# A change to a kernel

A Trainium2 kernel in raw Bass. Each change is traced through the code before it is run; then its result is given, and at the end why.

## The inputs

From the reference program:

~~~python
D_MODEL = 1024
BATCH = 1
SEQ = 1024
DEPTH = 1
HEAD_A = 64
N_HEADS_A = 8
C_A = N_HEADS_A * HEAD_A
R_DECAY = 64
R_ICLR = 64
R_VRES = 32
GN_EPS = HEAD_A * 1e-5
C_B = 512
CONV_W = 3
C_C = 512
POOL_WINDOWS = (2, 4, 8, 16)
N_POOL_GROUPS = 4
G_C = C_C // N_POOL_GROUPS
N_BRANCH = 3
BRANCH_W = 512
NORM_EPS = 1e-6
N_RWKV_IN = 4 * C_A + R_DECAY + R_ICLR
N_CONV_IN = 4 * C_B
N_POOL_IN = 2 * C_C
N_GATE_IN = N_BRANCH * D_MODEL
N_IN = N_RWKV_IN + N_CONV_IN + N_POOL_IN + N_GATE_IN
HEAD_DIM = 64
ATTN_HEADS = 8
ATTN_KV_HEADS = 2
ATTN_GROUP = ATTN_HEADS // ATTN_KV_HEADS
RET_HEADS = 8
ATTN_WIDTH = ATTN_HEADS * HEAD_DIM
KV_WIDTH = ATTN_KV_HEADS * HEAD_DIM
RET_WIDTH = RET_HEADS * HEAD_DIM
MIX_WIDTH = ATTN_WIDTH + RET_WIDTH
IN_PROJ = ATTN_WIDTH + 2 * KV_WIDTH + 4 * RET_WIDTH
WINDOW = 128
BLOCK = 128
RET_CHUNK = 128
ROPE_THETA = 10000.0
D_FF = -(-8 * D_MODEL // (3 * 256)) * 256
EPS = 1e-6
NEG_INF = -1e30
_drawn_inputs = setup_inputs
def setup_inputs(seed=0):
    out = dict(first_inputs(seed))
    for name, value in second_inputs(seed + 1).items():
        if name != "x":
            out[name + "_2"] = value
    return out
def setup_inputs(seed=0):
    import zlib
    import numpy as np
    out = dict(_drawn_inputs(seed))
    spreads = {}
    factors = {'rwkv_w_up': 8.0,
     'rwkv_a0': 3.438,
     'rwkv_gn_b': 6.503,
     'attn_norm_w_2': 4.329,
     'q_norm_w_2': 8.0,
     'k_norm_w_2': 8.0,
     'attn_sink_2': 8.0,
     'ret_norm_w_2': 8.0,
     'ffn_norm_w_2': 5.326}
    for name, (base, spread) in spreads.items():
        noise = np.random.default_rng([zlib.crc32(name.encode()), seed]).standard_normal(out[name].shape)
        drawn = base * np.exp(spread * noise) if base else spread * noise
        out[name] = __import__('jax').numpy.asarray(drawn.astype(out[name].dtype))
    for name, factor in factors.items():
        out[name] = (out[name] * factor).astype(out[name].dtype)
    return out
~~~

## The kernel

This version passes the check below. Parts that the changes do not touch are left out, as marked.

~~~python
from contextlib import ExitStack
import numpy as np
import concourse.bass as bass
from concourse import mybir
F32 = mybir.dt.float32
F32R = mybir.dt.float32r
ALU = mybir.AluOpType
ACT = mybir.ActivationFunctionType
AX_X = mybir.AxisListType.X
P = 128
D = 1024
S = 1024
HS = 512
# ... lines 14 to 18 left out
T_R, T_K, T_V, T_Z, T_WA = 0, 4, 8, 12, 16
# ... lines 20 to 28 left out
V_KA2, V_KA1, V_A0H, V_PSH = 95, 99, 103, 107
V_RETH = 111
V_ALL = 116
C_ID, C_TRI, C_MASK, C_BO, C_HS, C_ONE, C_INV, C_PW = 0, 128, 258, 386, 514, 516, 518, 582
# ... lines 33 to 58 left out
def tensor_tensor(out, in0, in1, op):
    return lambda e: e.tensor_tensor(out, in0, in1, op), (68 + 1.04 * cols(out), 148 + (165 if op == ALU.pow else 2.12) * cols(out))
def tensor_scalar(out, in0, s1, s2, op0, op1=None):
    if op1 is None:
        return lambda e: e.tensor_scalar(out, in0, s1, s2, op0), (68 + 1.04 * cols(out), 60 + 1.05 * cols(out))
    return lambda e: e.tensor_scalar(out, in0, s1, s2, op0, op1), (68 + 1.04 * cols(out), 60 + 1.05 * cols(out))
def scalar_tensor_tensor(out, in0, scalar, in1, op0, op1):
    return (lambda e: e.scalar_tensor_tensor(out=out, in0=in0, scalar=scalar, in1=in1, op0=op0, op1=op1),
            (128 + 1.04 * cols(out), 0))
# ... lines 68 to 71 left out
def tensor_copy(out, in_):
    return lambda e: e.tensor_copy(out, in_), (68 + 0.52 * cols(out), 60 + 3.4 * cols(out))
# ... lines 74 to 77 left out
def activation(out, in_, func, **kw):
    return lambda e: e.activation(out, in_, func, **kw), (120 + 0.84 * cols(out), 0)
def matmul(out, lhsT, rhs, **kw):
    if lhsT.dtype == F32R:
        t = max(0.417 * cols(rhs), 59 if cols(lhsT) <= 64 else 107)
    else:
        t = max(1.667 * cols(rhs), 107 if cols(lhsT) <= 64 else 214)
    return lambda e: e.matmul(out, lhsT, rhs, **kw), (t + 3, 0)
def transpose(out, in_, ident=None):
    if ident is None:
        return lambda e: e.transpose(out, in_), (68 + 1.04 * cols(out), 0)
    return lambda e: e.transpose(out, in_, ident), (109, 0)
def dma_start(out, in_):
    return lambda e: e.dma_start(out, in_), (500, 0)
class Lane:
    def __init__(self, sem, used, times, head, which=0):
        self.sem = sem
# ... lines 95 to 97 left out
        self.which = which
        self.count = 0
        self.code = []
        self.passed = {}
        self.clock = 0.0
# ... lines 103 to 112 left out
    def wait(self, *tokens):
        for t in tokens:
# ... lines 115 to 120 left out
            if self.passed.get(id(sem), 0) < value:
# ... lines 122 to 124 left out
        self.clock = max(self.clock, self.due(tokens) + HOP) + op[1][self.which]
    def do(self, op, *tokens):
        self.wait(*tokens)
        self.spend(op, tokens)
        self.count += 1
        self.code.append((op[0], self.sem, 1))
        self.times[id(self.sem), self.count] = self.clock
        return (self.sem, self.count)
# ... lines 133 to 136 left out
    def dma(self, slot, out, in_, *tokens):
# ... lines 138 to 143 left out
        self.times[id(slot.sem), slot.n] = self.clock + 2000 + int(np.prod(out.shape)) * 4 / 200
# ... lines 145 to 147 left out
    def at(self, op, *tokens):
        while self.early(tokens):
            yield
        return self.do(op, *tokens)
    def dma_at(self, slot, out, in_, *tokens):
        while self.early(tokens):
            yield
        return self.dma(slot, out, in_, *tokens)
    def play(self, e):
        for fn, sem, value in self.code:
# ... lines 158 to 163 left out
class Slot:
    def __init__(self, t, sem=None):
        self.t = t
        self.sem = sem
        self.n = 0
        self.home = None
        self.after = []
    def done(self, *tokens):
        self.after = list(tokens)
        if self.home is not None:
            self.home.free.append(self)
class Ring:
    def __init__(self, slots):
        self.free = []
# ... lines 178 to 182 left out
    def take(self):
        while not self.free:
            yield
        return self.free.pop(0)
def pause(n):
    for _ in range(n):
        yield
def build(nc, io, scratch="Internal"):
    ctx = ExitStack()
    def sem(name):
        return ctx.enter_context(nc.semaphore(name))
# ... lines 194 to 199 left out
    sp = Lane(sem("sp"), used, times, pe)
# ... lines 201 to 203 left out
    def sb(name, shape, dt=F32):
        n = int(np.prod(shape[1:])) * 4
        t = nc.alloc_sbuf_tensor_at(name, list(shape), dt, offset=mem["at"])
        mem["at"] += (n + 31) // 32 * 32
        assert mem["at"] <= 229344, (name, mem["at"])
        return t
    def ring(name, n, shape, dt=F32, dma=False):
        return Ring([Slot(sb(f"{name}{i}", shape, dt), sem(f"{name}{i}s") if dma else None) for i in range(n)])
# ... lines 212 to 215 left out
    ps_side = Ring([Slot(b) for b in banks[2:5]])
    ps_z = [Slot(b) for b in banks[5:8]]
    def now():
        return [(x.sem, x.count) for x in (pe, act, dve, pool)]
    mixd = dram("mixd", [16, P, S])
    yd = dram("yd", [12, P, S])
# ... lines 222 to 225 left out
    d2 = dram("d2", [8, 2, 16, 32, 32])
    vec = sb("vec", [P, V_ALL])
    cst = sb("cst", [P, C_ALL])
# ... lines 229 to 234 left out
    ident = cst[:, C_ID:C_ID + P]
    raw = ring("raw", 2, [P, 1024], dma=True)
    whl = Ring([Slot((sb(f"wh{i}", [P, 1024], F32R), sb(f"wl{i}", [P, 1024], F32R))) for i in range(2)])
    cslot = Slot(None, sem("cs"))
    units = {}
    def loader(plan, landed):
        for key, src in plan:
# ... lines 242 to 245 left out
        for key, src in plan:
# ... lines 247 to 258 left out
        while key not in units:
# ... lines 260 to 276 left out
    xsl = [Slot(None, sem(f"xs{h}")) for h in range(2)]
# ... lines 278 to 307 left out
    def norm(h, src, t_src, w0, dst, buf, t_free):
# ... lines 309 to 317 left out
        b, t1 = yield from rstd(acct, tk, msqt, rstt)
        toks = []
        for k in range(KT):
# ... lines 321 to 323 left out
            th = yield from act.at(activation(dst[0][:, k, :], nrm[:, k, :], ACT.Copy), t)
            tl = (yield from pool.at(tensor_tensor(dst[1][:, k, :], nrm[:, k, :], dst[0][:, k, :].bitcast(F32),
# ... lines 326 to 331 left out
    t_v = dve.do(tensor_scalar(vec[:, V_KA2:V_KA2 + 4], vec[:, V_KA:V_KA + 4], 0.5, None, ALU.mult), t_c)
    t_v = dve.do(tensor_scalar(vec[:, V_KA1:V_KA1 + 4], vec[:, V_KA:V_KA + 4], -0.5, 1.0, ALU.mult, ALU.add))
    t_v = dve.do(tensor_scalar(vec[:, V_A0H:V_A0H + 4], vec[:, V_A0:V_A0 + 4], 0.5, None, ALU.mult))
    t_v = dve.do(tensor_scalar(vec[:, V_PSH:V_PSH + 4], vec[:, V_PS:V_PS + 4], 0.5, None, ALU.mult))
    t_v = dve.do(tensor_scalar(vec[:, V_RETH:V_RETH + 4], vec[:, V_RET:V_RET + 4], 0.5, None, ALU.mult))
    streams = []
# ... lines 338 to 352 left out
    def start():
        for h in range(2):
            xtok[h] = yield from norm(
                h, lambda k, h=h: xs[:, k, HS * h:HS * h + HS], lambda k, h=h: t_x[h], V_PRE, xn[h],
                (sq, acc, msq, rst, sq), [None] if h == 0 else [(pe.sem, pe.count), (act.sem, act.count), (pool.sem, pool.count)])
# ... lines 358 to 369 left out
    t_start = now()
    mem["at"] = phase_base + 2 * 4096 + 2 * 8192
    st = ring("st", 5, [P, 1040], dma=True)
    for s in st.free:
        s.after = [pool.do(memset(s.t[:, 0:16], 0.0), t_start)] + t_start
    wdad = sb("wdad", [P, S])
    tok_mix = {}
    tok_y = {}
    tok_g = {}
    def in_group(n, h, w, wt):
        b = yield from ps_main.take()
        hi, lo = w.t
# ... lines 382 to 389 left out
    def mix_tile(n, w, wt):
# ... lines 391 to 393 left out
        rt = raws.t
        for h in range(2):
            b, t = yield from in_group(n, h, w, wt)
            ta = act.do(activation(rt[:, 16 + HS * h:16 + HS * h + HS], b.t[:, :], ACT.Copy), t, raws.after)
            b.done(ta)
        w.done(t)
        tp = pool.do(tensor_tensor(dif.t[:, 16:16 + S], rt[:, 15:15 + S], rt[:, 16:16 + S], ALU.subtract),
                     ta, raws.after, dif.after)
# ... lines 402 to 407 stand in the diff
            tok_mix[n] = td
        else:
            tok_mix[n] = store(dif, mixd[n], dif.t[:, 16:16 + S], td)
    def conv_tiles(i, ws):
        c = yield from st.take()
# ... lines 413 to 420 left out
        for h in range(2):
            b, t = yield from in_group(T_CU + i, h, w, wt)
            td = dve.do(tensor_tensor(cu.t[:, 16 + HS * h:16 + HS * h + HS], b.t[:, :],
# ... lines 424 to 429 left out
        ta = act.do(activation(y.t[:, 16:16 + S], cu.t[:, 16:16 + S], ACT.Copy, scale=cv[2]), td, t_c, y.after)
# ... lines 431 to 434 left out
        ty = ta
# ... lines 436 to 445 left out
        tz = yield from silu_tiles(T_CZ + i, w, wt, sz)
        td = dve.do(scalar_tensor_tensor(out=y.t[:, 16:16 + S], in0=y.t[:, 16:16 + S], scalar=0.5,
# ... lines 448 to 450 left out
    def silu_tiles(n, w, wt, sz):
        for h in range(2):
# ... lines 453 to 455 left out
            td = dve.do(scalar_tensor_tensor(out=v, in0=v, scalar=1.0, in1=b.t[:, :],
# ... lines 457 to 460 left out
    def pool_tiles(i):
# ... lines 462 to 471 left out
        for m in range(i + 1):
            o = s1 if m % 2 == 0 else s2
            tl = dve.do(tensor_tensor(
# ... lines 475 to 480 left out
        t1 = dve.do(tensor_tensor(o.t[:, 16:32], a.t[:, 16:32], iv, ALU.mult), tl, t_c, o.after)
        t1 = dve.do(tensor_tensor(o.t[:, 16:32], o.t[:, 16:32], u.t[:, 16:32], ALU.subtract), t1)
        t2 = dve.do(scalar_tensor_tensor(
# ... lines 484 to 489 left out
        tz = yield from silu_tiles(T_PZ + i, w, wt, sz)
        for h in range(2):
# ... lines 492 to 496 left out
            td = dve.do(scalar_tensor_tensor(
# ... lines 498 to 502 left out
    def gate_tile(n, w, wt):
# ... lines 504 to 507 left out
                        t, g.after)
            b.done(ta)
        w.done(t)
        tok_g[n] = store(g, gd[n], g.t[:, 16:16 + S], ta)
    def phase1():
# ... lines 513 to 519 stand in the diff
        for i in range(4):
            yield from pool_tiles(i)
        for i in range(24):
            w, wt = yield from weight(("in", T_G + i))
            yield from gate_tile(i, w, wt)
    NSEG = 8
    rkv = Slot((sb("rr", [P, 4, 128]), sb("rk", [P, 4, 128]), sb("rv", [P, 4, 192])), sem("rkvs"))
    rz = Slot(sb("rz", [P, 4, 128]), sem("rzs"))
    tw = sb("tw", [65, 128])
    lam = sb("lam", [P, 512])
    at = sb("at", [P, 4, 128])
    ep = sb("ep", [P, 4, 2, 65])
    en = sb("en", [P, 4, 2, 65])
    kk = sb("kk", [P, 4, 128])
    tmp = sb("tmp", [P, 4, 128])
    kp = sb("kp", [P, 4, 128])
# ... lines 536 to 566 stand in the diff
              dve.do(memset(tt[32:64, :, 0:32], 0.0), t_start),
              dve.do(memset(sc[64:128, :], 1.0), t_start),
              pool.do(memset(rkv.t[2][:, :, 0:64], 0.0), t_start),
# ... lines 570 to 621 stand in the diff
            te = (yield from pe.at(matmul(b.t[:, 130 * i:130 * i + 130], lam[:, P * i:P * i + P],
                                               cst[:, C_TRI:C_TRI + 130], start=True, stop=True), t, b.after))
        b2 = yield from ps_side.take()
        for i in range(2):
# ... lines 626 to 679 stand in the diff
                bb = yield from ps_side.take()
                for ii in range(2):
                    i = 2 * half + ii
                    for c in range(2):
                        q = P * (2 * ii + c)
# ... lines 685 to 738 stand in the diff
            na = j // 4 + 1
            w = 31 - j
            o = tml[:, 0:na * w].rearrange("p (a i) -> p a i", a=na)
            colj = ttl.t[:, 0:na, j:j + 1].to_broadcast([P, na, w])
            rowj = ltl.t[:, j, j + 1:32].unsqueeze(1).to_broadcast([P, na, w])
# ... lines 744 to 784 stand in the diff
            for i in range(4):
                pe.quiet(matmul(z1.t[:, P * i:P * i + P], ar[:, i, c, :], sbd[:, i, :],
                                                      start=(i == 0), stop=False, skip_group_check=True), rdy, stt, z1.after)
            for h in range(8):
# ... lines 789 to 805 stand in the diff
                    z3.t[q:q + 64, 64 * (h // 2):64 * (h // 2) + 64], bkt[:, c, 64 * h:64 * h + 64],
                    wv[:, c, 64 * h:64 * h + 64], start=True, stop=True), t, z3.after))
            for h in range(8):
# ... lines 809 to 815 stand in the diff
                cc = slice(64 * q, 64 * q + 64)
                t1 = (yield from dve.at(tensor_tensor(
                    stm[r, :, :], z3.t[r, 0:256].rearrange("p (i v) -> p i v", i=4), sbd[r, :, cc], ALU.add), ts, stt))
                new.append(t1)
            z3.after = list(new)
# ... lines 821 to 884 stand in the diff
    done_rwkv = []
    def wait_rwkv():
        while "rwkv" not in flags:
            yield
# ... lines 889 to 895 stand in the diff
    def fresh(slot, tokens):
        slot.after = list(tokens)
        return slot
    yh = [sb(f"y{x}", [P, 12, HS], F32R) for x in "hl"]
    mh = [sb(f"m{x}", [P, KT, HS], F32R) for x in "hl"]
    gring = Ring([fresh(Slot(sb(f"gr{i}", [P, 3, HS]), sem(f"gr{i}s")), t_p1) for i in range(2)])
# ... lines 902 to 908 left out
    xrs = [Slot(sb("xr0", [P, KT, HS]), sem("xr0s"))]
# ... lines 910 to 912 left out
    xrs.append(Slot(sb("xr1", [P, KT, HS]), sem("xr1s")))
# ... lines 914 to 920 left out
    tok_m = {}
    tok_out = {}
    tok_x1 = {}
    def y_load(h, free):
        for q in (4, 7, 10, 1):
# ... lines 926 to 932 stand in the diff
                tb = yield from pool.at(tensor_tensor(yh[1][:, i, :], s.t[:, j, :], yh[0][:, i, :].bitcast(F32), ALU.subtract), ta, free)
                tok_yh[h, i] = [ta, tb]
                yield
            s.done(ta, tb)
# ... lines 937 to 947 left out
    def proj(h):
        held = {}
        idx = 0
        for n in range(KT):
            m = t = None
            for br in (1, 2, 0):
# ... lines 954 to 973 left out
                td = dve.do(scalar_tensor_tensor(out=p.t[:, :], in0=g.t[:, br, :], scalar=1.0, in1=b.t[:, :],
# ... lines 975 to 983 left out
            tb = dve.do(tensor_tensor(mh[1][:, n, :], m.t[:, :], mh[0][:, n, :].bitcast(F32), ALU.subtract), ta,
# ... lines 985 to 988 left out
    def out_proj(h):
        for n in range(KT):
            w, wt = yield from weight(("out", h, n))
            hi, lo = w.t
# ... lines 993 to 1001 left out
    def sum_squares(src, wait_src, tk_free):
        tk = prev = None
        for k in range(KT):
# ... lines 1005 to 1007 left out
            if k == 0:
                prev = (p, ta)
# ... lines 1010 to 1018 left out
    def post(h):
        out, xr = outs[h], xrs[h]
        tx = yield from sp.dma_at(xr, xr.t[:, :, :], io["x"][:, :, HS * h:HS * h + HS].rearrange("k p s -> p k s"), shared["outfree"])
# ... lines 1022 to 1026 left out
        b, t1 = yield from rstd(acc3, tk, ms3, rs3)
# ... lines 1028 to 1041 left out
        tk = yield from sum_squares(lambda k: xr.t[:, k, :], w_x, (pe.sem, pe.count))
# ... lines 1043 to 1045 left out
        b, t1 = yield from rstd(acc3, tk, ms3, rs3)
        toks = []
        for k in range(KT):
# ... lines 1049 to 1051 left out
            th = yield from act.at(activation(xn[h][0][:, k, :], p.t[:, :], ACT.Copy), t, shared["outfree"])
# ... lines 1053 to 1059 left out
        shared["accfree"] = (pe.sem, pe.count)
# ... lines 1061 to 1083 left out
    t_p3 = [tok_out[1, KT - 1]] + [x.after for x in gring.free] + [(pe.sem, pe.count)]
# ... lines 1085 to 1089 left out
    sg = Ring([fresh(Slot(sb(f"sg{i}", [P, S]), sem(f"sg{i}s")), t_p3) for i in range(5)])
    rt_r = Ring([fresh(Slot(sb(f"rt{i}", [P, S]), sem(f"rt{i}s")), t_p3) for i in range(1)])
# ... lines 1092 to 1096 left out
    dec = sb("dec", [P, 32])
# ... lines 1098 to 1103 left out
    os_r = Ring([fresh(Slot(sb(f"os{i}", [64, HS]), sem(f"os{i}s")), t_p3) for i in range(1)])
    h_at = mem["at"]
    vhl = [sb(f"v{x}", [P, 8, P], F32R) for x in "hl"]
    kd = Slot(sb("kd", [P, 2, S]), sem("kds"))
# ... lines 1108 to 1115 left out
    c2 = Slot(None, sem("c2s"))
    for dst, src in ((cos, io["cos"]), (sin, io["sin"]), (amask, io["amask"]), (dec, io["dec"])):
        t_c2 = sp.dma(c2, dst[:, :], src, t_p3)
    idx = Slot(dmt, sem("idxs"))
# ... lines 1120 to 1139 left out
    rdy = {}
# ... lines 1141 to 1166 left out
        hi, lo = w.t
# ... lines 1168 to 1171 left out
    def plain(x, scale=1.0):
# ... lines 1173 to 1199 left out
        ta = yield from act.at(activation(sq_.t[:, :], x.t[:, :], ACT.Square), t_x, sq_.after)
# ... lines 1201 to 1217 left out
        bb = []
# ... lines 1219 to 1259 left out
    def attention():
        for kv in range(2):
# ... lines 1262 to 1265 left out
            for b in range(8):
# ... lines 1267 to 1329 left out
                shared["att"] = [tv, (pe.sem, pe.count), (act.sem, act.count)]
# ... lines 1331 to 1333 left out
        rdy[key] = yield from rope(x, t_x, x.t[:, :], None)
# ... lines 1335 to 1337 left out
        prev = shared.get("ret", [])
# ... lines 1339 to 1350 left out
        tz = []
# ... lines 1352 to 1398 left out
        tx = []
# ... lines 1400 to 1552 left out
        td = dve.do(tensor_tensor(d, d, b.t[:, :], ALU.add), tok, t_ld[h], tok_h.get((h, n)))
# ... lines 1554 to 1557 left out
        while (h, k) not in tok_mx:
# ... lines 1559 to 1579 left out
        b, t1 = yield from rstd(acc5, tk, ms3, rs3)
# ... lines 1581 to 1616 left out
        free = now()
# ... lines 1618 to 1636 left out
        free = now() + [x.after for x in sg.free]
        whl.add([fresh(x, free) for x in w_slots])
        aring.add([fresh(x, free) for x in a_slots])
# ... lines 1640 to 1642 left out
        hi, lo = w.t
# ... lines 1644 to 1652 left out
        ta = act.do(activation(p.t[:, :], b.t[:, :], ACT.Tanh, scale=0.5), t, p.after)
        td = dve.do(scalar_tensor_tensor(out=p.t[:, :], in0=p.t[:, :], scalar=1.0, in1=b.t[:, :],
                                         op0=ALU.add, op1=ALU.mult), ta)
        b.done(td)
        b, t = yield from ffn_group(wu, wut, h)
        td = dve.do(tensor_tensor(p.t[:, :], p.t[:, :], b.t[:, :], ALU.mult), t, td)
        b.done(td)
        th = act.do(activation(a.t[0][:, h, :], p.t[:, :], ACT.Copy), td, a.after)
# ... lines 1661 to 1731 left out
    vec = np.concatenate([
        cols(f("pre_norm_w")[0]), cols(f("post_norm_w")[0]), cols(f("attn_norm_w_2")[0]), cols(f("ffn_norm_w_2")[0]),
        cols(f("mu_shift")[0]), cols(f("rwkv_k_k")[0]), cols(f("rwkv_k_a")[0]), cols(f("rwkv_r_k")[0].reshape(-1)),
        cols(f("rwkv_a0")[0]), cols(f("rwkv_gn_w")[0]), cols(f("rwkv_gn_b")[0]), cols(f("conv_w")[0].reshape(-1)),
        cols(f("pool_scale")[0]), cols(f("ret_norm_w_2")[0]),
        np.tile(f("q_norm_w_2")[0], 2)[:, None], np.tile(f("k_norm_w_2")[0], 2)[:, None]], axis=1)
# ... lines 1738 to 1748 left out
    dec = np.zeros((P, 32), np.float32)
# ... lines 1750 to 1755 left out
    tti = np.zeros((P, 8, 32), np.float32)
# ... lines 1757 to 1792 left out
~~~

## The check

Each version is built for the chip and then run in the instruction-level simulator with its race detector on. The run must end, and the outputs must be finite and agree with the reference within bounds. A version can fail by a data race, a semaphore race, a deadlock, NaN or inf, wrong values, a read of memory that it has not written, or a refusal by the build. The simulator fills memory that was never written with NaN and refuses most reads of bytes that still belong to an earlier tile.

## Change 1, to the kernel above

~~~diff
--- before.py
+++ after.py
@@ -402,6 +402,9 @@
         out = wdad[:, :] if n == T_WA else dif.t[:, 16:16 + S]
         td = dve.do(scalar_tensor_tensor(out=out, in0=dif.t[:, 16:16 + S], scalar=mu, in1=rt[:, 16:16 + S],
                                                      op0=ALU.mult, op1=ALU.add), tp, t_c, t_start)
+        if T_Z <= n < T_Z + 4:
+            ta = act.do(activation(rt[:, 16:16 + S], out, ACT.Tanh, scale=0.5), td)
+            td = dve.do(scalar_tensor_tensor(out=out, in0=rt[:, 16:16 + S], scalar=1.0, in1=out, op0=ALU.add, op1=ALU.mult), ta)
         raws.done(td)
         if n == T_WA:
             dif.done(td)
@@ -513,7 +516,7 @@
         for n in order[0:17]:
             w, wt = yield from weight(("in", n))
             yield from mix_tile(n, w, wt)
-            if n == T_V + 3:
+            if n == T_R + 3:
                 streams.append(rwkv())
         for i in range(4):
             yield from conv_tiles(i, None)
@@ -536,31 +539,32 @@
     bk = sb("bk", [P, 4, 2, 128])
     ars = [sb(f"ar{i}", [P, 4, 2, 128]) for i in range(2)]
     dcys = [sb(f"dcy{i}", [P, 4, 2]) for i in range(2)]
-    gm = sb("gm", [P, 16, 128])
+    gms = [sb(f"gm{i}", [P, 16, 128]) for i in range(2)]
     bkt = sb("bkt", [P, 2, 512])
     wv = sb("wv", [P, 2, 512])
     tt = sb("tt", [64, 16, 64])
-    bv = sb("bv", [P, 4, 128])
+    bvs = [sb(f"bv{i}", [P, 4, 128]) for i in range(2)]
     sc = sb("sc", [P, 16])
     ltl = Slot(sb("ltl", [P, 32, 32]), sem("ltls"))
     ttl = Slot(sb("ttl", [P, 8, 32]), sem("ttls"))
     tti = sb("tti", [P, 8, 32])
     tml = sb("tml", [P, 8 * 32])
-    t11 = sb("t11", [32, 16, 32])
-    zs = sb("zs", [64, 16, 32])
+    t11zs = sb("t11zs", [64, 16, 32])
+    t11, zs = t11zs[0:32, :, :], t11zs[32:64, :, :]
     rw = sb("rw", [64, 512])
     sbd = sb("sbd", [P, 4, 128])
     stm = sb("stm", [P, 4, 64])
     yt = sb("yt", [P, 8, 64])
     yq = sb("yq", [P, 8, 64])
     gns = sb("gns", [P, 32])
-    ych = sb("ych", [P, 4, 128])
-    zth = sb("zth", [P, 4, 128])
-    ya = Slot(sb("ya", [P, 4, 128]), sem("yas"))
+    ych = yq[:, :, :].rearrange("p (i a) v -> p i (a v)", i=4)
     ttsl = Slot(None, sem("ttss"))
     print("rwkv mem end", mem["at"])
-    shared = {"chain": [None], "gn": [None], "prep": [None], "within": [None], ("arfree", 0): [None], ("arfree", 1): [None]}
+    shared = {"chain": [None], "gn": [None], "operands": [None], "turned": [None], "rw": None, "wvf": None}
     flags = {}
+    def until(key):
+        while key not in flags:
+            yield
     def rwkv():
         t0 = [dve.do(memset(tw[64:65, :], 1.0), t_start),
               pool.do(memset(sbd[:, :, :], 0.0), t_start),
@@ -570,52 +574,62 @@
               sp.dma(ttsl, tti[:, :, :], io["tti"], t_start)]
         shared["init"] = t0
         shared["state"] = t0
-        streams.append(rwkv_operands(0))
+        flags["gn", -1] = True
+        streams.append(rwkv_operands())
+        streams.append(rwkv_within())
+        streams.append(rwkv_states())
         yield
+    def rwkv_operands():
         for s in range(NSEG):
-            while ("operands", s) not in flags:
-                yield
-            yield from rwkv_within(s)
-            yield from rwkv_chain(s)
-            if "gn" in flags:
-                while not flags["gn"]:
-                    yield
-            flags["gn"] = False
+            if s:
+                yield from until(("turned", s - 1))
+            yield from operands(s)
+            flags["operands", s] = True
+    def rwkv_within():
+        for s in range(NSEG):
+            yield from until(("operands", s))
+            yield from within(s)
+            flags["within", s] = True
+    def rwkv_states():
+        for s in range(NSEG):
+            yield from until(("gram", s))
+            yield from turn(s)
+            flags["turned", s] = True
+            yield from until(("within", s))
+            yield from below(s)
+            yield from chain(s)
+            yield from until(("gn", s - 1))
             streams.append(rwkv_out(s))
-        while not flags["gn"]:
-            yield
+        yield from until(("gn", NSEG - 1))
         flags["rwkv"] = True
-    def rwkv_operands(s):
+    def operands(s):
         t0 = P * s
         t0s = shared["init"]
         ar = ars[s % 2]
+        free = shared["turned"]
         rt, kt, vt = rkv.t
-        mixes = [tok_mix[T_R + i] for i in range(4)] + [tok_mix[T_K + i] for i in range(4)] + [tok_mix[T_V + i] for i in range(4)]
         def seg(n, a, z):
             return mixd[n:n + 4, :, a:z].rearrange("i p s -> p i s")
-        (yield from sp.dma_at(rkv, kt[:, :, :], seg(T_K, t0, t0 + P), mixes, rkv.after, t_start))
-        (yield from sp.dma_at(rkv, rt[:, :, :], seg(T_R, t0, t0 + P), rkv.after))
-        lo = 0 if s else 64
-        t_in = yield from sp.dma_at(rkv, vt[:, :, lo:192], seg(T_V, t0 - 64 + lo, t0 + P), rkv.after, t0s)
-        t = yield from act.at(activation(tw[0:64, :], wdad[0:64, t0:t0 + P], ACT.Tanh), tok_mix[T_WA], shared["prep"], t0s)
+        yield from sp.dma_at(rkv, kt[:, :, :], seg(T_K, t0, t0 + P), [tok_mix[T_K + i] for i in range(4)], rkv.after, t_start)
+        t_in = yield from sp.dma_at(rkv, rt[:, :, :], seg(T_R, t0, t0 + P), [tok_mix[T_R + i] for i in range(4)])
+        t = yield from act.at(activation(tw[0:64, :], wdad[0:64, t0:t0 + P], ACT.Tanh), tok_mix[T_WA], free, t0s)
         b = yield from ps_side.take()
         t = yield from pe.at(matmul(b.t[:, :], tw[:, :], wup[:, :], start=True, stop=True), t, b.after, t_c, t0s)
         b2 = yield from ps_side.take()
         for i in range(4):
             ta = (yield from pe.at(matmul(b2.t[:, P * i:P * i + P], aup[64:128, P * i:P * i + P],
                                                wdad[64:128, t0:t0 + P], start=True, stop=True), b2.after, tok_mix[T_WA], t_c))
-        yield from pause(2)
-        t = yield from act.at(activation(lam[:, :], b.t[:, :], ACT.Tanh, scale=0.5), t, shared["prep"])
+        t = yield from act.at(activation(lam[:, :], b.t[:, :], ACT.Tanh, scale=0.5), t, free)
         b.done(t)
         t = yield from pool.at(tensor_scalar(lam[:, :], lam[:, :], 1.0, None, ALU.add), t)
         for i in range(4):
             ta1 = (yield from act.at(activation(at[:, i, :], b2.t[:, P * i:P * i + P], ACT.Tanh, scale=0.5,
-                                                     bias=vec[:, V_A0H + i:V_A0H + i + 1]), ta, t_v, shared["prep"]))
+                                                     bias=vec[:, V_A0H + i:V_A0H + i + 1]), ta, t_v, free))
         b2.done(ta1)
         yield
         kkb = vec[:, V_KK:V_KK + 4].unsqueeze(2).to_broadcast([P, 4, P])
-        t_kk = yield from dve.at(tensor_tensor(kk[:, :, :], kt[:, :, :], kkb, ALU.mult), t_in, shared["prep"])
-        t_sq = yield from act.at(activation(tmp[:, :, :], kk[:, :, :], ACT.Square), t_kk, shared["prep"])
+        t_kk = yield from dve.at(tensor_tensor(kk[:, :, :], kt[:, :, :], kkb, ALU.mult), t_in, free)
+        t_sq = yield from act.at(activation(tmp[:, :, :], kk[:, :, :], ACT.Square), t_kk, free)
         yield
         b = yield from ps_side.take()
         for i in range(2):
@@ -626,54 +640,53 @@
             te2 = (yield from pe.at(matmul(b2.t[:, 130 * i:130 * i + 130], lam[:, P * (2 + i):P * (2 + i) + P],
                                                 cst[:, C_TRI:C_TRI + 130], start=True, stop=True), t, b2.after))
         yield
+        for x, (bb, tx) in enumerate(((b, te), (b2, te2))):
+            v = bb.t[:, 0:260].rearrange("p (i c e) -> p i c e", i=2, c=2)
+            yield from act.at(activation(ep[:, 2 * x:2 * x + 2, :, :], v, ACT.Exp), tx, free)
+            t_e = yield from act.at(activation(en[:, 2 * x:2 * x + 2, :, :], v, ACT.Exp, scale=-1.0), tx, free)
+            bb.done(t_e)
         b3 = yield from ps_side.take()
         for c in range(2):
             for i in range(4):
                 ts = (yield from pe.at(matmul(b3.t[0:64, 8 * c + 2 * i:8 * c + 2 * i + 2],
                                                         tmp[:, i, 64 * c:64 * c + 64], cst[:, C_HS:C_HS + 2],
                                                         start=True, stop=True), t_sq, b3.after))
+        t_ss = ts
         yield
-        tep = []
-        for x, (bb, tx) in enumerate(((b, te), (b2, te2))):
-            v = bb.t[:, 0:260].rearrange("p (i c e) -> p i c e", i=2, c=2)
-            ta = yield from act.at(activation(ep[:, 2 * x:2 * x + 2, :, :], v, ACT.Exp), tx, shared["prep"])
-            tb = yield from act.at(activation(en[:, 2 * x:2 * x + 2, :, :], v, ACT.Exp, scale=-1.0), tx, shared["prep"])
-            bb.done(tb)
-        t_e = tb
-        ts = yield from dve.at(tensor_scalar(sc[0:64, :], b3.t[0:64, 0:16], 1e-24, None, ALU.max), ts, shared["prep"])
+        ts = yield from dve.at(tensor_scalar(sc[0:64, :], b3.t[0:64, 0:16], 1e-24, None, ALU.max), ts, free)
         b3.done(ts)
         ts = yield from dve.at(reciprocal(sc[0:64, :], sc[0:64, :]), ts)
-        yield
         ts = yield from dve.at(tensor_scalar(sc[0:64, :], sc[0:64, :], -0.5, None, ALU.mult), ts)
         v4 = lambda x: x.rearrange("p i (c t) -> p i c t", c=2)
-        t_a = yield from dve.at(tensor_tensor(ar[:, :, :, 0:64], v4(kk[:, :, :]), ep[:, :, :, 0:64], ALU.mult), t_kk, t_e, shared["arfree", s % 2])
-        t_r = yield from pool.at(tensor_tensor(ar[:, :, :, 64:128], v4(rt[:, :, :]), ep[:, :, :, 1:65], ALU.mult), t_in, t_e, shared["arfree", s % 2])
-        t_d = yield from act.at(activation(dcys[s % 2][:, :, :], ep[:, :, :, 64], ACT.Copy), t_e, shared["arfree", s % 2])
+        t_a = yield from dve.at(tensor_tensor(ar[:, :, :, 0:64], v4(kk[:, :, :]), ep[:, :, :, 0:64], ALU.mult), t_kk, t_e, free)
+        t_r = yield from pool.at(tensor_tensor(ar[:, :, :, 64:128], v4(rt[:, :, :]), ep[:, :, :, 1:65], ALU.mult), t_in, t_e, free)
+        t_d = yield from act.at(activation(dcys[s % 2][:, :, :], ep[:, :, :, 64], ACT.Copy), t_e, free)
         t_b = (yield from dve.at(scalar_tensor_tensor(out=tmp[:, :, :], in0=at[:, :, :], scalar=1.0, in1=kk[:, :, :],
-                                                      op0=ALU.add, op1=ALU.mult), ta1, ts, (pe.sem, pe.count)))
+                                                      op0=ALU.add, op1=ALU.mult), ta1, t_ss))
         for i in range(4):
             t_k = (yield from dve.at(tensor_scalar(kp[:, i, :], at[:, i, :], vec[:, V_KA2 + i:V_KA2 + i + 1],
-                                                        vec[:, V_KA1 + i:V_KA1 + i + 1], ALU.mult, ALU.add), ta1, shared["prep"]))
+                                                        vec[:, V_KA1 + i:V_KA1 + i + 1], ALU.mult, ALU.add), ta1, free))
         yield
         t_b = (yield from dve.at(tensor_tensor(bk[:, :, :, 0:64], v4(tmp[:, :, :]), en[:, :, :, 1:65], ALU.mult),
-                     t_b, t_e, shared["prep"]))
-        t_k = yield from dve.at(tensor_tensor(kp[:, :, :], kp[:, :, :], kt[:, :, :], ALU.mult), t_k)
+                     t_b, t_e, free))
+        t_k = yield from dve.at(tensor_tensor(kp[:, :, :], kp[:, :, :], kt[:, :, :], ALU.mult), t_k, t_in)
         yield
         t_kb = (yield from dve.at(tensor_tensor(bk[:, :, :, 64:128], v4(kp[:, :, :]), en[:, :, :, 1:65], ALU.mult),
-                      t_k, shared["prep"]))
+                      t_k, free))
         for i in range(4):
             t_p = (yield from dve.at(scalar_tensor_tensor(
                 out=tmp[:, i, :], in0=rt[:, i, :], scalar=vec[:, V_RK + i:V_RK + i + 1], in1=kp[:, i, :],
                 op0=ALU.mult, op1=ALU.mult), t_b, t_k))
-        shared["operands", s] = (ts, t_a, t_r, t_kb, t_k, t_p, t_in, t_d)
-        flags["operands", s] = True
+        while T_V + 3 not in tok_mix:
+            yield
+        lo = 0 if s else 64
+        t_in = yield from sp.dma_at(rkv, vt[:, :, lo:192], seg(T_V, t0 - 64 + lo, t0 + P), [tok_mix[T_V + i] for i in range(4)], free, t0s)
+        shared["ops", s] = (ts, t_a, t_r, t_kb, t_k, t_p, t_in, t_d)
         print("{:8.1f}".format(pe.clock/1e3), "operands", s)
-    def rwkv_within(s):
-        t0s = shared["init"]
-        fr = shared["chain"]
-        rt, kt, vt = rkv.t
-        ar = ars[s % 2]
-        ts, t_a, t_r, t_kb, t_k, t_p, t_in, t_d = shared["operands", s]
+    def within(s):
+        ar, gm = ars[s % 2], gms[s % 2]
+        ts, t_a, t_r, t_kb, t_k, t_p, t_in, t_d = shared["ops", s]
+        fr = shared.get(("chain", s % 2))
         for par in range(2):
             hp = 64 * par
             for half in range(2):
@@ -685,54 +698,23 @@
                         t = (yield from pe.at(matmul(
                             bb.t[:, q:q + P], bk[hp:hp + 64, i, c, :], ar[hp:hp + 64, i, c, :], start=True, stop=True),
                             t_a, t_r, t_kb, bb.after))
-                yield
                 for ii in range(2):
                     i = 2 * half + ii
                     for c in range(2):
                         q = P * (2 * ii + c)
                         hc = 8 * c + 2 * i + par
-                        td = (yield from dve.at(scalar_tensor_tensor(
+                        t_g = (yield from dve.at(scalar_tensor_tensor(
                             out=gm[:, hc, :], in0=bb.t[:, q:q + P], scalar=sc[:, hc:hc + 1], in1=cst[:, C_MASK:C_MASK + P],
                             op0=ALU.mult, op1=ALU.mult), t, ts, fr))
-                bb.done(td)
-        t_g = td
+                bb.done(t_g)
+        shared["gram", s] = [t_g, t]
+        flags["gram", s] = True
         for blk in range(2):
             q = 32 * blk
             t = yield from sp.dma_at(ltl, d1[s, blk].rearrange("q s t -> s q t"), gm[q:q + 32, :, q:q + 32], t_g, ltl.after)
         for g in range(4):
             t_l = yield from sp.dma_at(ltl, ltl.t[32 * g:32 * g + 32, :, :], d1[s].rearrange("b q s t -> (b q) s t"), t)
-        t_i = yield from pool.at(tensor_copy(ttl.t[:, :, :], tti[:, :, :]), t0s, ttl.after)
-        for c in range(2):
-            bb = yield from ps_side.take()
-            for i in range(4):
-                t = yield from pe.at(transpose(bb.t[:, P * i:P * i + P], bk[:, i, c, :], ident), bb.after, t_kb)
-            yield
-            scb = sc[:, 8 * c:8 * c + 8].unsqueeze(2).to_broadcast([P, 8, 64])
-            td = (yield from dve.at(tensor_tensor(
-                bkt[:, c, :].rearrange("p (h k) -> p h k", h=8), bb.t[:, :].rearrange("p (h k) -> p h k", h=8), scb, ALU.mult),
-                t, ts, fr))
-            bb.done(td)
-        t_bkt = td
-        for c in range(2):
-            bb = yield from ps_side.take()
-            for i in range(4):
-                t = (yield from pe.at(transpose(bb.t[:, P * i:P * i + P], vt[:, i, 64 * c:64 * c + P], ident),
-                          bb.after, t_in))
-            yield
-            ta = yield from act.at(activation(wv[64:128, c, :], bb.t[64:128, :], ACT.Copy), t, fr)
-            bb.done(ta)
-        t_wv = ta
-        bb = yield from ps_side.take()
-        t = (yield from pe.at(matmul(bb.t[:, :], cst[:, C_BO:C_BO + P], tmp[:, :, :].rearrange("p i t -> p (i t)"),
-                                            start=True, stop=True), t_p, bb.after))
-        yield
-        t_bv = (yield from dve.at(tensor_tensor(bv[:, :, :], bb.t[:, :].rearrange("p (i t) -> p i t", i=4),
-                                                       vt[:, :, 64:192], ALU.mult), t, t_in, shared["gn"]))
-        bb.done(t_bv)
-        rkv.done(t_bv, t_k, t_p, t_r, (pe.sem, pe.count))
-        shared["prep"] = now()
-        if s + 1 < NSEG:
-            streams.append(rwkv_operands(s + 1))
+        t_i = yield from pool.at(tensor_copy(ttl.t[:, :, :], tti[:, :, :]), shared["init"], ttl.after)
         print("{:8.1f}".format(pe.clock/1e3), "inv starts", s)
         tn = t_i
         for j in range(31):
@@ -744,41 +726,68 @@
             dst = ttl.t[:, 0:na, j + 1:32]
             tn = yield from dve.at(tensor_tensor(o, colj, rowj, ALU.mult), tn, t_l)
             tn = yield from dve.at(tensor_tensor(dst, dst, o, ALU.add), tn)
-            yield
         ltl.done(tn)
         print("{:8.1f}".format(pe.clock/1e3), "inv done", s)
         for g in range(4):
             t = yield from sp.dma_at(ttl, d2[s].rearrange("b q (a g) i -> g (b q) a i", g=4)[g], ttl.t[32 * g:32 * g + 32, :, :], tn)
         ttl.done(t)
+        shared["inverse", s] = t
+    def turn(s):
+        rt, kt, vt = rkv.t
+        fr = shared["chain"]
+        ts, t_a, t_r, t_kb, t_k, t_p, t_in, t_d = shared["ops", s]
+        for c in range(2):
+            bb = yield from ps_side.take()
+            for i in range(4):
+                t = yield from pe.at(transpose(bb.t[:, P * i:P * i + P], bk[:, i, c, :], ident), bb.after, t_kb)
+            scb = sc[:, 8 * c:8 * c + 8].unsqueeze(2).to_broadcast([P, 8, 64])
+            t_bkt = (yield from dve.at(tensor_tensor(
+                bkt[:, c, :].rearrange("p (h k) -> p h k", h=8), bb.t[:, :].rearrange("p (h k) -> p h k", h=8), scb, ALU.mult),
+                t, ts, fr))
+            bb.done(t_bkt)
+        for c in range(2):
+            bb = yield from ps_side.take()
+            for i in range(4):
+                t = (yield from pe.at(transpose(bb.t[:, P * i:P * i + P], vt[:, i, 64 * c:64 * c + P], ident),
+                          bb.after, t_in))
+            t_wv = yield from act.at(activation(wv[64:128, c, :], bb.t[64:128, :], ACT.Copy), t, fr)
+            bb.done(t_wv)
+        bb = yield from ps_side.take()
+        t = (yield from pe.at(matmul(bb.t[:, :], cst[:, C_BO:C_BO + P], tmp[:, :, :].rearrange("p i t -> p (i t)"),
+                                            start=True, stop=True), t_p, bb.after))
+        t_bv = (yield from dve.at(tensor_tensor(bvs[s % 2][:, :, :], bb.t[:, :].rearrange("p (i t) -> p i t", i=4),
+                                                       vt[:, :, 64:192], ALU.mult), t, t_in, shared["gn"]))
+        bb.done(t_bv)
+        rkv.done(t_bv, t_k, t_p, t_r, t)
+        shared["turned"] = now()
+        shared["now", s] = [t_bkt, t_wv, t_a, t_r, t_bv, t_d]
+        print("{:8.1f}".format(pe.clock/1e3), "turned", s)
+    def below(s):
+        gm = gms[s % 2]
+        fr = shared["chain"]
         for blk in range(2):
             q = 32 * blk
-            t_t = yield from sp.dma_at(ttsl, tt[q:q + 32, :, q:q + 32], d2[s, blk].rearrange("q c i -> c q i"), t, fr, t0s)
-        yield from pause(8)
-        t = yield from dve.at(transpose(t11[:, :, :].rearrange("p q c -> p (q c)"), tt[0:32, :, 0:32]), t_t, shared["within"])
-        yield
+            t_t = yield from sp.dma_at(ttsl, tt[q:q + 32, :, q:q + 32], d2[s, blk].rearrange("q c i -> c q i"), shared["inverse", s],
+                                       fr, shared["init"])
+        t = yield from dve.at(transpose(t11[:, :, :].rearrange("p q c -> p (q c)"), tt[0:32, :, 0:32]), t_t, shared["rw"])
         bb = yield from ps_side.take()
         for q in range(16):
             tz = (yield from pe.at(matmul(bb.t[32:64, 32 * q:32 * q + 32], gm[0:32, q, 32:64], t11[:, q, :],
-                                                      start=True, stop=True), t, bb.after))
-        yield
-        t = (yield from act.at(activation(zs[32:64, :, :].rearrange("p q c -> p (q c)"), bb.t[32:64, :], ACT.Copy), tz,
-                   shared["within"]))
+                                                      start=True, stop=True), t, bb.after, shared["gram", s]))
+        t = (yield from act.at(activation(zs[:, :, :].rearrange("p q c -> p (q c)"), bb.t[32:64, :], ACT.Copy), tz, shared["rw"]))
         bb.done(t)
-        yield
         bb = yield from ps_side.take()
         for q in range(16):
-            tz = (yield from pe.at(matmul(bb.t[0:32, 32 * q:32 * q + 32], zs[32:64, q, :], tt[32:64, q, 32:64],
+            tz = (yield from pe.at(matmul(bb.t[0:32, 32 * q:32 * q + 32], zs[:, q, :], tt[32:64, q, 32:64],
                                                       start=True, stop=True), t, t_t, bb.after))
-        yield
         t = (yield from act.at(activation(tt[0:32, :, 32:64], bb.t[0:32, :].rearrange("p (q c) -> p q c", q=16), ACT.Copy),
                    tz, fr))
         bb.done(t)
-        shared["ready"] = [t, t_t, t_g, t_bkt, t_wv, t_a, t_r, t_bv, t_d]
-        shared["within"] = now()
-        print("{:8.1f}".format(pe.clock/1e3), "within", s)
-    def rwkv_chain(s):
-        rdy = shared["ready"]
-        ar = ars[s % 2]
+        shared["now", s] += [t, t_t, shared["gram", s]]
+        print("{:8.1f}".format(pe.clock/1e3), "below", s)
+    def chain(s):
+        ar, gm = ars[s % 2], gms[s % 2]
+        rdy = shared["now", s]
         for c in range(2):
             z1, z2, z3 = ps_z
             stt = shared["state"]
@@ -789,17 +798,13 @@
                 t = (yield from pe.at(matmul(z1.t[0:64, 64 * h:64 * h + 64], gm[64:128, 8 * c + h, 0:64],
                                                        wv[64:128, c, 64 * h:64 * h + 64], start=False, stop=True,
                                                        skip_group_check=True)))
-            yield
-            t = yield from act.at(activation(rw[:, :], z1.t[0:64, :], ACT.Copy), t, shared["rw"] if "rw" in shared else None)
-            yield
+            t = yield from act.at(activation(rw[:, :], z1.t[0:64, :], ACT.Copy), t, shared["rw"])
             for h in range(8):
                 t = (yield from pe.at(matmul(z2.t[0:64, 64 * h:64 * h + 64], tt[:, 8 * c + h, :],
                                                        rw[:, 64 * h:64 * h + 64], start=True, stop=True), t, z2.after))
             shared["rw"] = t
-            yield
-            t = yield from act.at(activation(wv[0:64, c, :], z2.t[0:64, :], ACT.Copy), t, shared["wvf"] if "wvf" in shared else None)
+            t = yield from act.at(activation(wv[0:64, c, :], z2.t[0:64, :], ACT.Copy), t, shared["wvf"])
             z2.after = [t]
-            yield
             for h in range(8):
                 q = 64 * (h % 2)
                 ts = (yield from pe.at(matmul(
@@ -809,7 +814,6 @@
                 ty = (yield from pe.at(matmul(
                     z1.t[64:128, 64 * h:64 * h + 64], gm[:, 8 * c + h, 64:128], wv[:, c, 64 * h:64 * h + 64],
                     start=False, stop=True, skip_group_check=True), t))
-            yield
             new = []
             for q in range(2):
                 r = slice(64 * q, 64 * q + 64)
@@ -821,64 +825,49 @@
             for q in range(2):
                 r = slice(64 * q, 64 * q + 64)
                 cc = slice(64 * q, 64 * q + 64)
-                dec = dcys[s % 2][r, :, c:c + 1].to_broadcast([64, 4, 64])
+                d = dcys[s % 2][r, :, c:c + 1].to_broadcast([64, 4, 64])
                 new.append((yield from dve.at(tensor_tensor(
-                    sbd[r, :, cc], stm[r, :, :], dec, ALU.mult), new[q], ty)))
+                    sbd[r, :, cc], stm[r, :, :], d, ALU.mult), new[q], ty)))
             shared["state"] = new[2:]
+            yield from until(("gn", s - 1))
             ta = (yield from act.at(activation(yt[64 * c:64 * c + 64, :, :].rearrange("p h v -> p (h v)"),
                                                     z1.t[64:128, :], ACT.Copy), ty, shared["gn"]))
             z1.after = [ta, t]
-            yield
         shared["wvf"] = ty
-        shared["chain"] = [ty, ts, new[3], new[2]]
+        shared["chain"] = shared["chain", s % 2] = [ty, ts, new[3], new[2]]
         shared["y"] = ta
         print("{:8.1f}".format(pe.clock/1e3), "chain", s)
-        shared["arfree", s % 2] = shared["chain"]
     def rwkv_out(s):
         t0 = P * s
         prev = shared["gn"]
         tz = (yield from sp.dma_at(rz, rz.t[:, :, :], mixd[T_Z:T_Z + 4, :, t0:t0 + P].rearrange("i p s -> p i s"),
                     [tok_mix[T_Z + i] for i in range(4)], rz.after, t_start))
         t = yield from dve.at(tensor_reduce(gns[:, 0:8], yt[:, :, :], AX_X, ALU.add), shared["y"], prev)
-        yield
         t = yield from dve.at(tensor_scalar(gns[:, 8:16], gns[:, 0:8], 1.0 / 64, None, ALU.mult), t)
-        yield
         mb = gns[:, 8:16].unsqueeze(2).to_broadcast([P, 8, 64])
         t = yield from dve.at(tensor_tensor(yt[:, :, :], yt[:, :, :], mb, ALU.subtract), t)
-        yield
         ta = yield from act.at(activation(yq[:, :, :], yt[:, :, :], ACT.Square), t, prev)
-        yield
         t = yield from dve.at(tensor_reduce(gns[:, 16:24], yq[:, :, :], AX_X, ALU.add), ta)
-        yield
         t = yield from dve.at(tensor_scalar(gns[:, 16:24], gns[:, 16:24], 1.0 / 64, GN_EPS, ALU.mult, ALU.add), t)
         t = yield from pool.at(tensor_tensor(gns[:, 24:32], gns[:, 16:24], cst[:, C_PW:C_PW + 8], ALU.pow), t)
-        yield from pause(2)
         rb = gns[:, 24:32].unsqueeze(2).to_broadcast([P, 8, 64])
         t = yield from dve.at(tensor_tensor(yt[:, :, :], yt[:, :, :], rb, ALU.mult), t)
-        yield
         b = yield from ps_side.take()
         for i in range(4):
             t1 = (yield from pe.at(transpose(b.t[:, P * i:P * i + P], yt[:, 2 * i:2 * i + 2, :].rearrange("p h v -> p (h v)"),
                                                   ident), t, b.after))
-        th = yield from act.at(activation(zth[:, :, :], rz.t[:, :, :], ACT.Tanh, scale=0.5), tz, prev)
-        yield
         for i in range(4):
             t = (yield from act.at(activation(ych[:, i, :], b.t[:, P * i:P * i + P], ACT.Identity,
                                                    scale=vec[:, V_GW + i:V_GW + i + 1], bias=vec[:, V_GB + i:V_GB + i + 1]), t1, prev))
         b.done(t)
-        th = (yield from dve.at(scalar_tensor_tensor(out=zth[:, :, :], in0=zth[:, :, :], scalar=1.0, in1=rz.t[:, :, :],
-                                                     op0=ALU.add, op1=ALU.mult), th))
-        rz.done(th)
-        yield
-        t = yield from pool.at(tensor_tensor(ych[:, :, :], ych[:, :, :], bv[:, :, :], ALU.add), t)
-        yield from pause(2)
-        t = (yield from dve.at(scalar_tensor_tensor(out=ya.t[:, :, :], in0=ych[:, :, :], scalar=0.5, in1=zth[:, :, :],
-                                                    op0=ALU.mult, op1=ALU.mult), t, th, ya.after))
-        td = yield from sp.dma_at(ya, yd[0:4, :, t0:t0 + P].rearrange("i p s -> p i s"), ya.t[:, :, :], t)
-        ya.after = [td]
-        tok_y[0] = td
-        shared["gn"] = [t, t1, (pool.sem, pool.count)]
-        flags["gn"] = True
+        t = yield from pool.at(tensor_tensor(ych[:, :, :], ych[:, :, :], bvs[s % 2][:, :, :], ALU.add), t)
+        t = (yield from dve.at(scalar_tensor_tensor(out=rz.t[:, :, :], in0=ych[:, :, :], scalar=0.5, in1=rz.t[:, :, :],
+                                                    op0=ALU.mult, op1=ALU.mult), t, tz))
+        td = yield from sp.dma_at(rz, yd[0:4, :, t0:t0 + P].rearrange("i p s -> p i s"), rz.t[:, :, :], t)
+        rz.after = [td]
+        tok_y["a", s] = td
+        shared["gn"] = [t, t1]
+        flags["gn", s] = True
         print("{:8.1f}".format(pe.clock/1e3), "rwkv out", s)
     drive(phase1())
     mem["at"] = phase_base + 2 * 4096 + 2 * 8192
@@ -889,7 +878,7 @@
     print("{:8.1f}".format(pe.clock/1e3), "phase1 ends")
     drive(wait_rwkv())
     print("{:8.1f}".format(pe.clock/1e3), "rwkv ends")
-    t_p1 = now() + [tok_y[0]] + [x.after for x in st.free]
+    t_p1 = now() + [tok_y["a", 7]] + [x.after for x in st.free]
     ps_side.add(ps_z)
     for z in ps_z:
         z.after = z.after + t_p1[:4]
@@ -926,7 +915,7 @@
             s = yield from gring.take()
             ids = [10, 11, 0] if q == 10 else [q, q + 1, q + 2]
             for j, i in enumerate(ids):
-                t = yield from sp.dma_at(s, s.t[:, j, :], yd[i, :, HS * h:HS * h + HS], tok_y[i] if i > 3 else tok_y[0], s.after)
+                t = yield from sp.dma_at(s, s.t[:, j, :], yd[i, :, HS * h:HS * h + HS], tok_y[i] if i > 3 else tok_y["a", 4 * h + 3], s.after)
             yield
             for j, i in enumerate(ids):
                 ta = yield from act.at(activation(yh[0][:, i, :], s.t[:, j, :], ACT.Copy), t, free)
~~~

### Trace

1. Hunks in order.
   - `mix_tile`: two new ops for tiles 12 to 15 (Z), on `rt` and `dif.t`.
   - `phase1`: `rwkv()` starts after tile `T_R + 3`.
   - Buffers: `gms` and `bvs` doubled; `t11` and `zs` share `t11zs`; `ych` becomes a view of `yq`; `zth` and `ya` go.
   - `shared` keys renamed; `until` added; the stream that ran within and chain split into within and states, beside the operands stream.
   - `operands`: waits become `free = shared["turned"]`; the V load moves last.
   - `within`, `turn`, `below`, `chain`: reordered, with `gms[s % 2]`.
   - `rwkv_out`: in-place result in `rz.t`; tokens `tok_y["a", s]`.
   - `t_p1` and `y_load` use those tokens.

2. Mix tile. For n=12, `td` on DVE writes `dif.t`; ACT writes `rt[:, 16:16 + S]` with wait `td`. The POOL subtract that reads `rt[:, 15:15 + S]` is behind `tp`, which `td` waited for, so the overwrite follows both readers. The second DVE op waits for `ta`, and `raws.done(td)` and the store carry the new `td`. Column 15 is untouched. The stored value is (tanh(z/2)+1)·z, and `rwkv_out` multiplies it by 0.5·`ych`, as the old `zth` path did. No value changes.

3. Space. Per partition: `gms` +8192, `bvs` +2048, `t11`/`zs` −2048, and `ych`, `zth`, `ya` −6144. Net +2048 bytes. `phase_base` and the sizes before it are left out, so no total can be formed. `t11` occupies partitions 0–31 and `zs` 32–63, the partitions each was used on before. The matmul with `zs[:, q, :]` still pairs with `tt[32:64, q, 32:64]`, so both operands start at 32.

4. `ych` over `yq`. Does ACT overwrite `yq` while the reduction reads it? The ACT Identity waits for `t1` (PE), whose transposes waited for a DVE op later in the token chain than `tensor_reduce(gns[:, 16:24], yq…)`. The next segment's Square waits for `prev = shared["gn"] = [t, t1]`, and `t` is the last read of `ych`. POOL's last op precedes `t`, so dropping its count loses nothing.

5. Reuse of operand buffers. `operands(1)` begins after `("turned", 0)`, and `free = now()` was taken after the gram and turn ops were emitted. That covers `bk`, `sc`, `tmp`, `kp`, `lam` and `en`. For `ars[s % 2]` and `dcys`, the last readers are in `chain(s-2)`; the states stream emits it before `turn(s-1)`, so `now()` covers it. At s=7 the reader is `chain(5)`, emitted before `turn(6)`. `t_b` overwrites `tmp` after `t_ss`, the PE read, so the missing `(pe.sem, pe.count)` is replaced.

6. `gms`. `within(2)` writes `gms[0]` with `fr = shared.get(("chain", 0))`. It cannot begin before `operands(2)`, hence after `turned(1)`, hence after `chain(0)` is emitted, so the tokens are those of segment 0. The `d1` DMA that read `gms[0]` is upstream of `t_l`, the inverse, `d2`, `tt` and `chain(0)`. For s=0 and 1 the value is None, a form already used in wait lists.

7. `bkt`, `wv`, `tt`, `bvs`. `turn(s)` runs after `chain(s-1)` is emitted and waits on `shared["chain"]`. `tt` is loaded in `below(s)` behind the same tokens. `bvs[s % 2]` was read by `rwkv_out(s-2)`; `chain(s-1)` held `until(("gn", s-2))`, so `shared["gn"]` covers it. `yt` is written after `until(("gn", s - 1))`.

8. `t11` and `zs` are rewritten with wait `shared["rw"]`, a PE token of the previous chain, later than their PE readers. The Trainium skill's TensorE page states that matmuls start and complete in program order, so that token covers the readers.

9. Can the streams block each other? `ps_side` has three banks here. `operands` holds at most two, since both exponentials now release `b` and `b2` before `b3`; every other stream holds one and waits on no flag while holding it. One bank always returns. The ops wait only on tokens already emitted, so no cycle arises.

10. Dictionary lookups. `operands(0)` reads K, R and WA entries of `tok_mix`; V has an explicit loop. `order` is left out, so its sequence is not settled here. The Z entries are looked up in `rwkv_out(0)`, after gram, two DRAM round trips, 31 inversion steps and a chain; the printed lines show no missing entry.

11. `rkv.sem`. K load gives 16, R load 32, V load 48. `t_kk`, `t_r` and `t_k` wait for 32. Could V's increments meet that wait? The DMA page of the Trainium skill says two in-flight DMAs on one semaphore can satisfy an intermediate count early. At s=0 the V load waits for the V tile stores, whose DVE ops come after tile `T_R + 3`. At s≥1 its listed tokens, `free`, `t0s` and old stores, do not name the R load. What orders it is other SP work in between: the `d2` stores wait `tn` and mix or gate stores wait DVE/ACT ops; an op of theirs that follows `t_kk` or `t_sq` implies 32 was reached. That interleaving is plausible, because inversion `s-1` overlaps `operands(s)`, but it is not written as a token. The body of `dma` is left out too. This stays a possible semaphore race, not a certain one.

12. `rz` is loaded, overwritten in place after `tz`, stored behind `t`, and the next load waits for `rz.after = [td]`; its semaphore never has two transfers open. `y_load` waits `tok_y["a", 4 * h + 3]`: s=3 for columns 0–511, s=7 for 512–1023, and earlier stores are serialised before it.

13. Weighing. All buffer reuse closes on printed tokens. The riskiest new access is the wait for 32 on `rkv.sem` with the V load behind it; at s=0 the `tok_mix[T_V + i]` tokens hold it back, later the intervening SP waits probably do. The forecast is a pass, with a semaphore race as the main alternative.

Verdict before the run: it passes the check (chance of passing: 62 in 100).

### Result

The version failed with a semaphore race.

~~~text
SemaphoreRace: SP (I-401) increments semaphore 115:rkvs from 176 to 192 and is not ordered after DVE (I-16616)'s wait for it >= 176, which can be met by SP (I-396) (incremented it to 160), SP (I-397) (incremented it to 176) and also by SP (I-397) (incremented it to 176) and this update: on hardware the wait may pass after either.
~~~

## Trying a fix

Step 11 found this race on `rkv.sem`. In segment 3, K raises `rkvs` to 160, R (I-397) to 176 and V (I-401) to 192; DVE I-16616 waits for 176. V needs tokens from both engines that wait for that count: `t_kk` on DVE and `t_r` on POOL.

~~~diff
--- before.py
+++ after.py
@@ -681,5 +681,5 @@
             yield
         lo = 0 if s else 64
-        t_in = yield from sp.dma_at(rkv, vt[:, :, lo:192], seg(T_V, t0 - 64 + lo, t0 + P), [tok_mix[T_V + i] for i in range(4)], free, t0s)
+        t_in = yield from sp.dma_at(rkv, vt[:, :, lo:192], seg(T_V, t0 - 64 + lo, t0 + P), [tok_mix[T_V + i] for i in range(4)], free, t0s, t_kk, t_r)
         shared["ops", s] = (ts, t_a, t_r, t_kb, t_k, t_p, t_in, t_d)
         print("{:8.1f}".format(pe.clock/1e3), "operands", s)
~~~

SP now issues the V load only after `t_kk` and `t_r`, each behind its engine's wait for the R count, so V's increment cannot meet either wait. Both tokens exist before the load and neither needs V, so no cycle arises. Space and counts stay the same. The next K load already follows V's readers through `rkv.after`. The remaining risk is a second race or wrong values after segment 3 that this stop hid, perhaps in left-out code. Chance of passing: 82 in 100.

The patched version passed the check.

The run confirms that ordering V behind the wait for R cures the race (not run on a chip). "V needs tokens from both engines" is false: `t_kk` alone already follows the K and R increments that either wait counts. `t_r` is thus more order than needed, and no run tested either token alone. The patch gives up overlap of the V load with the operations up to `t_r`; K and R still load first.

## Why change 1 failed

The deciding rule behind the message: where a wait is all that shows its engine that the counted DMAs have landed, a DMA's increment that the wait did not count must be ordered after the wait or after the increments it counted. Before the change the one `t_in`, from V, stood for the segment's full count, so no consumer waited in the middle. The Trainium skill's DMA page agrees that a shared count can pass early; a chip could compute on stale `kt` or `rt` (not run).

The trace in hindsight. Step 11 found the place and then let it go. It saw that at s≥1 the V load's tokens "do not name the R load", relied on "other SP work in between" and called that "plausible". No chain from `t_kk`'s wait to the V load was written out. For s=0, step 13 says that the `tok_mix[T_V + i]` tokens "hold it back", but those tokens come from the V tiles' stores, and no printed line places them after `t_kk`'s wait or after the K and R increments, so this was not shown either.

The printed call settles the direct tokens: `[tok_mix[T_V + i] for i in range(4)], free, t0s`, with `free = shared["turned"]` read at the top of `operands`, before this segment's waits. The `at` generators in between only delay emission at build time; they add no wait on SP. An incidental store between them protects only if its own wait traces back to the DVE operation or to the K and R increments, and nothing printed ensures this.

Step 13 then ranked a missing edge as "probably" closed. With the shared-semaphore rule already cited in step 11, it should have decided the forecast. The patched version writes the edge as tokens. The recounts in steps 3 and 9 hold.

To carry over. When a change makes a consumer wait on an intermediate count of a semaphore shared by several DMAs, and that wait is all that shows it the counted DMAs have landed, require that the next DMA on that semaphore is ordered after that consumer's wait or after the increments it counts. A token on the DMA gives that order, and so does an earlier wait on its queue that traces back to either; build order alone, or other work on the queue whose waits are not traced back, is no substitute.
